# A change to a kernel

A Trainium2 kernel in raw Bass. Each change is traced through the code before it is run; then its result is given, and at the end why.

## The inputs

From the reference program:

~~~python
D_MODEL = 1024
BATCH = 1
SEQ = 256
DEPTH = 2
N_EVEN = (DEPTH + 1) // 2
N_ODD = DEPTH // 2
D_A = D_MODEL // 2
D_B = D_MODEL // 2
CONV_A = 31
CONV_B = 3
D_IN_EVEN = 2 * D_A + 3 * D_B
D_RNN = D_MODEL
RNN_BLOCK = 256
RNN_HEADS = D_RNN // RNN_BLOCK
CONV_C = 4
LRU_C = 8.0
N_EXPERTS = 16
N_EXPERT_GROUPS = 4
EXPERTS_PER_GROUP = N_EXPERTS // N_EXPERT_GROUPS
TOP_K = 2
D_EXPERT = D_MODEL
MOE_BLOCK = 128
LN_EPS = 1e-5
ALPHA = (2.0 * DEPTH) ** 0.25
BETA = (8.0 * DEPTH) ** -0.25
HEAD_DIM = 64
A_HEADS = 4
IDX_HEADS = 8
IDX_DIM = 64
DSA_TOPK_MAX = 256
DSA_IDX_SCALE = (IDX_HEADS ** -0.5) * (IDX_DIM ** -0.5)
B_HEADS = 4
MOBA_BLOCK = 256
MOBA_TOPK = 3
MOBA_Q_CHUNK = 64
C_HEADS = 8
Q_BLOCK = 128
D_FF = 2816
ROPE_THETA = 10000.0
RMS_EPS = 1e-6
A_WIDTH = A_HEADS * HEAD_DIM
B_WIDTH = B_HEADS * HEAD_DIM
C_WIDTH = C_HEADS * HEAD_DIM
MIX_WIDTH = A_WIDTH + B_WIDTH + C_WIDTH
IN_WIDTH = sum(IN_SIZES)
_drawn_inputs = setup_inputs
def setup_inputs(seed=0):
    out = dict(first_inputs(seed))
    for name, value in second_inputs(seed + 1).items():
        if name != "x":
            out[name + "_2"] = value
    return out
def setup_inputs(seed=0):
    import zlib
    import numpy as np
    out = dict(_drawn_inputs(seed))
    spreads = {}
    factors = {'even_a_ln_g': 2.682,
     'even_a_ln_b': 2.754,
     'odd_b_gate_a': 7.209,
     'odd_b_gate_x': 6.414,
     'a_q_norm_2': 6.952,
     'a_k_norm_2': 7.623,
     'b_q_norm_2': 7.714,
     'b_k_norm_2': 7.604,
     'c_q_norm_2': 6.119,
     'c_k_norm_2': 6.311}
    for name, (base, spread) in spreads.items():
        noise = np.random.default_rng([zlib.crc32(name.encode()), seed]).standard_normal(out[name].shape)
        drawn = base * np.exp(spread * noise) if base else spread * noise
        out[name] = __import__('jax').numpy.asarray(drawn.astype(out[name].dtype))
    for name, factor in factors.items():
        out[name] = (out[name] * factor).astype(out[name].dtype)
    return out
~~~

## The kernel

This version passes the check below. Parts that the changes do not touch are left out, as marked.

~~~python
from contextlib import ExitStack
import concourse.bass as bass
from concourse import mybir
ALU = mybir.AluOpType
ACT = mybir.ActivationFunctionType
AX = mybir.AxisListType.X
F32 = mybir.dt.float32
F32R = mybir.dt.float32r
I32 = mybir.dt.int32
P = 128
SEQ = 256
TB = SEQ // P
D = 1024
KC = D // P
SLOT = 2048
RAW_SLOTS = 6
SPLIT_SLOTS = 3
AHEAD = 3
DEPTH = 2
ALPHA = (2.0 * DEPTH) ** 0.25
LN_EPS = 1e-5
RMS_EPS = 1e-6
# ... lines 23 to 44 left out
D_FF = 2816
FF_COLS = 256
FF_GROUPS = D_FF // FF_COLS
FF_CHUNKS = 3 * FF_GROUPS
X_LAYERS = 5
HD = 64
IN_WIDTH = 3792
IN_COLS = 474
IN_GROUPS = IN_WIDTH // IN_COLS
# ... lines 54 to 71 left out
C_ODD_OUT = C_GATES + 2
C_LAYERS = C_ODD_OUT + KC
C_FFN1 = 0
C_MIX_IN = C_FFN1 + FF_CHUNKS
C_MIX_OUT = C_MIX_IN + 2 * IN_GROUPS
C_FFN2 = C_MIX_OUT + KC
# ... lines 78 to 91 left out
class N:
    def __init__(self, base, *terms):
        self.base, self.terms = base, terms
    def __add__(self, n):
        return N(self.base + n, *self.terms)
    def __sub__(self, n):
        return self + (-n)
    def times(self, m):
        return N(self.base * m, *[(r, k * m) for r, k in self.terms])
    def plus(self, reg, k):
        if isinstance(reg, int):
            return self + reg * k
        return N(self.base, *self.terms, (reg, k))
    @property
    def v(self):
        out = self.base
        for r, k in self.terms:
            out = r * k + out
        return out
# ... lines 111 to 116 left out
def build_program(nc, A, out):
    ctx = ExitStack()
    with ctx:
        base = (nc.sbuf_base + 63) // 64 * 64
        place = [base]
        def at(name, shape, dt=F32):
            cols = 1
            for s in shape[1:]:
                cols *= s
            t = nc.alloc_sbuf_tensor_at(name, shape, dt, offset=place[0])
            place[0] += (cols * 4 + 31) // 32 * 32
            assert place[0] <= nc.sbuf_usable_end, name
            return t
        def sem(name):
            return ctx.enter_context(nc.semaphore(name))
# ... lines 132 to 137 left out
        xT_hi = at("xT_hi", [P, KC, SEQ], F32R)
        xT_lo = at("xT_lo", [P, KC, SEQ], F32R)
# ... lines 140 to 153 left out
        lneps = at("lneps", [P, 1])
        rmeps = at("rmeps", [P, 1])
        onec = at("onec", [P, 1])
# ... lines 157 to 162 stand in the diff
        spt = at("spt", [P, 4, 8])
        head_gain = at("head_gain", [P, 6, HD])
        fb = at("fb", [P, C_HEADS])
# ... lines 166 to 223 left out
        xn = at("xn", [P, TB, D])
        sg = at("sg", [P, 2, 512])
        hb = at("hb", [P, 512])
        hT_hi = at("hT_hi", [P, 2, 2, SEQ], F32R)
        hT_lo = at("hT_lo", [P, 2, 2, SEQ], F32R)
        place[0] = region
        proj = at("proj", [P, TB, IN_WIDTH])
# ... lines 231 to 252 left out
        QKT_BYTES = 20 * SEQ * 4
        sq = nc.alloc_sbuf_tensor_at("sq", [P, TB, 16 * HD], F32, offset=after_qkt - QKT_BYTES)
        rt_d = nc.alloc_sbuf_tensor_at("rt_d", [P, TB, 9 * HD], F32, offset=after_qkt - QKT_BYTES + 8192)
        rt_p = nc.alloc_sbuf_tensor_at("rt_p", [P, TB, 9 * HD], F32, offset=after_qkt - QKT_BYTES + 12800)
        acc = ctx.enter_context(nc.psum_tensor("acc", [P, 4, 512], F32))
        W = ctx.enter_context(nc.psum_tensor("W", [P, 4, 512], F32))
        landed = [sem(f"landed{i}") for i in range(RAW_SLOTS)]
        hi_ready = sem("hi_ready")
        lo_ready = sem("lo_ready")
        used = sem("used")
        x_in = sem("x_in")
        small_in = sem("small_in")
        consts = sem("consts")
        ident_ok = sem("ident_ok")
        vec_ps = sem("vec_ps")
        vecs_ok = sem("vecs_ok")
        wr_ok = sem("wr_ok")
        xt_ps, xt_hi_s, xt_lo_s = sem("xt_ps"), sem("xt_hi_s"), sem("xt_lo_s")
        tm_act, tm_dve = sem("tm_act"), sem("tm_dve")
        ln_in = sem("ln_in")
        ln_mv, ln_std, ln_rs = sem("ln_mv"), sem("ln_std"), sem("ln_rs")
        ln_x1a, ln_x0, ln_x1 = sem("ln_x1a"), sem("ln_x0"), sem("ln_x1")
        x_ready = sem("x_ready")
        ev = {n: sem("ev_" + n) for n in ("pad", "sig", "a", "bx", "tp", "tr", "product", "summed", "conv", "back", "mv", "std", "an", "an_ps", "silu", "done")}
        od = {n: sem("od_" + n) for n in ("pad", "tp", "tr", "xc", "hi", "lo", "gates", "ri", "nla", "exp", "m2", "sqrt", "h", "out_hi", "done", "sp", "sp2")}
        rt = {n: sem("rt_" + n) for n in ("logitsT", "logits_sb", "logits", "max", "exp", "chosen", "ranks", "counts", "ready")}
# ... lines 279 to 285 stand in the diff
        ov = [{n: sem(f"ov{i}_" + n) for n in ("landed", "free", "tensor", "scalar", "vector")} for i in range(DEPTH)]
        stored = sem("stored")
        block = ctx.enter_context(nc.Block())
        def slot_of(c):
            return c.base % RAW_SLOTS
        def split_slot(c):
            return c.base % SPLIT_SLOTS
# ... lines 293 to 301 left out
        OV_STEPS = {"tensor": ("gathered", "turned", "hidden_turned", "added"),
                    "scalar": ("tokens", "choice", "gated", "out"),
                    "vector": ("pick", "hidden", "hidden_turned_back")}
        def ov_done(o, step, k):
            engine = next(n for n, steps in OV_STEPS.items() if step in steps)
            steps = OV_STEPS[engine]
# ... lines 308 to 327 left out
        def _(sp):
            def load(c, src, shape, after_moe=None):
                if after_moe is not None:
                    layer, i = after_moe
                    sp.wait_ge(moe_used, raw_freed(layer, i))
                if c.terms or c.base >= RAW_SLOTS:
                    sp.wait_ge(lo_ready, (c - (RAW_SLOTS - 1)).v)
                k, n = shape
                dst = raw[slot_of(c)][:, 0:k * n].rearrange("p (k n) -> p k n", k=k)
                sp.dma_start(dst, src).then_inc(landed[slot_of(c)], 16)
# ... lines 338 to 345 left out
            def out_projection(c0, w, order=range(KC)):
                for i, k in enumerate(order):
                    load(c0 + i, rows(w, k * P, 1, 0, D), (1, D))
# ... lines 349 to 379 left out
            def ffn(c0, l, which):
# ... lines 381 to 386 left out
                def first_after_moe(i):
                    if which == 1:
                        sp.wait_ge(moe_used, raw_freed(1, i))
# ... lines 390 to 418 left out
            sp.dma_start(x[:], A["x"].rearrange("a (b p) d -> p (a b) d", p=P)).then_inc(x_in, 16)
# ... lines 420 to 428 left out
            out_projection(N(C_ODD_OUT), A["odd_w_out"][0])
            moe(1, C_ODD_OUT + KC, (od["done"], 2))
            with sp.Fori(0, DEPTH) as l:
                c0 = N(C_LAYERS).plus(l, LAYER_CHUNKS)
                ffn(c0 + C_FFN1, l, 1)
                w_in = A["w_in_2"][bass.ds(l, 1)].rearrange("a k n -> (a k) n")
                w_out = A["w_out_2"][bass.ds(l, 1)].rearrange("a k n -> (a k) n")
# ... lines 436 to 444 stand in the diff
            def load_ln(i):
                which, layer = 1 + i % 2, i // 2
                pool.dma_start(lng[:], A[f"ln{which}_g"][layer].partition_broadcast(P)).then_inc(ln_in, 16)
# ... lines 448 to 450 left out
            g.affine_select(ident[:], ident[:], [[-1, P]], ALU.not_equal, 1.0, base=0, channel_multiplier=1)
# ... lines 452 to 480 left out
            def layer_norm(i):
# ... lines 482 to 487 left out
                if i + 1 < 2 * DEPTH:
                    pool.wait_ge(x_ready, i + 2)
                    load_ln(i + 1)
            pool.wait_ge(tm_act, EVEN_IN // 512)
            pool.wait_ge(tm_dve, EVEN_IN // 512)
# ... lines 493 to 498 left out
            with pool.Fori(0, DEPTH) as l:
                pool.wait_ge(x_ready, (N(X_LAYERS - 1, (l, 3))).v)
# ... lines 501 to 505 left out
                pool.wait_ge(tm_act, (N(9 + INDEX_GROUP + 1, (l, IN_GROUPS))).v)
                pool.wait_ge(tm_dve, (N(9 + INDEX_GROUP + 1, (l, IN_GROUPS))).v)
# ... lines 508 to 510 left out
        def _(act):
            s = nc.scalar
            def split(c, cols=SLOT, after_moe=None):
                if after_moe is not None:
                    act.wait_ge(moe_used, MOE_LAYER * (after_moe + 1))
                act.wait_ge(landed[slot_of(c)], landed_count(c).v)
                if c.terms or c.base >= SPLIT_SLOTS:
                    act.wait_ge(used, (c - (SPLIT_SLOTS - 1)).v)
                s.activation(w_hi[split_slot(c)][:, 0:cols], raw[slot_of(c)][:, 0:cols], ACT.Copy).then_inc(hi_ready, 1)
            def transposed(call, gain=None):
                for q in range(4):
                    act.wait_ge(xt_ps, (call.times(4) + (q + 1)).v)
                    if gain is None:
                        last = s.activation(xT_hi[:, 2 * q:2 * q + 2, :].rearrange("p a t -> p (a t)"), W[:, q, :], ACT.Copy)
                    else:
                        for kk in range(2):
                            last = s.activation(xT_hi[:, 2 * q + kk, :], W[:, q, kk * SEQ:(kk + 1) * SEQ], ACT.Copy,
                                                scale=gain(2 * q + kk))
                    last.then_inc(xt_hi_s, 1)
            def projection(c0, dst, groups, n):
                for j in range(groups):
                    split(c0 + (2 * j + AHEAD), n_after(c0 + (2 * j + AHEAD)))
                    act.wait_ge(used, (c0 + (2 * j + 2)).v)
                    s.activation(dst[:, 0, n * j:n * (j + 1)], W[:, (2 * j) % 4, 0:n], ACT.Copy).then_inc(tm_act, 1)
# ... lines 535 to 542 left out
            def layer_norm(i, c_next=None):
                if c_next is not None:
                    split(N(c_next), after_moe=i // 2)
                act.wait_ge(ln_mv, i + 1)
                s.activation(std[:], mv[:, :, 1], ACT.Sqrt, bias=lneps[:]).then_inc(ln_std, 1)
# ... lines 548 to 555 stand in the diff
            projection(N(C_EVEN_IN), u_even, EVEN_IN // 512, 512)
            for i, names in enumerate(VEC_SETS):
                n = sum(r for _, r in names)
                c0 = VEC_AT[names[0][0]]
                act.wait_ge(vec_ps, 1)
                last = s.activation(vecs[:, c0:c0 + n], acc[:, 1 + i, 0:n], ACT.Copy)
            last.then_inc(vecs_ok, 1)
            act.wait_ge(tm_dve, EVEN_IN // 512)
# ... lines 564 to 586 left out
            s.activation(std[:], mv[:, :, 1], ACT.Sqrt, bias=lneps[:]).then_inc(ev["std"], 1)
            for i in range(2):
# ... lines 589 to 591 left out
                for kk in range(2):
                    c = 2 * i + kk
                    last = s.activation(a2[:, c, :], W[:, 2 + i, kk * SEQ:(kk + 1) * SEQ], ACT.Silu,
                                        bias=vec("even_a_ln_b", c), scale=vec("even_a_ln_g", c))
            act.drain()
            s.activation(xT_hi[:, 0:4, :], a2[:], ACT.Copy).then_inc(ev["silu"], 1)
            def out_projection(c0):
                for k in range(KC):
                    split(c0 + (k + AHEAD), n_after(c0 + (k + AHEAD)) if k + AHEAD < KC else SLOT)
# ... lines 601 to 605 left out
            def softplus():
                act.wait_ge(od["sp"], 1)
# ... lines 608 to 637 left out
            def more_rounds(layer):
                o = ov[layer]
                with act.Fori(0, ROUNDS - 1) as r:
                    with act.Fori(0, NE) as e:
# ... lines 642 to 651 left out
                        s.activation(Y[:], W[:, 2, :], ACT.Copy, scale=gslot[:]).then_inc(o["scalar"], 1)
# ... lines 653 to 664 left out
            def mixed_hi(h, done, signal):
                act.wait_ge(od[done], h + 1)
                s.activation(xT_hi[:, 4 * h:4 * h + 4, :], xc[:, 4 * h:4 * h + 4, :], ACT.Copy).then_inc(od[signal], 1)
            def gates(i):
                act.wait_ge(od["gates"], i + 1)
                s.activation(lru_r[:, i, :], W[:, i % 4, 0:SEQ], ACT.Sigmoid, bias=vec("odd_b_gate_a", i))
                s.activation(lru_i[:, i, :], W[:, i % 4, SEQ:2 * SEQ], ACT.Sigmoid, bias=vec("odd_b_gate_x", i)).then_inc(od["ri"], 1)
            def decay(h):
# ... lines 673 to 677 left out
                s.activation(lru_t[:, own], lru_t[:, own], ACT.Sqrt).then_inc(od["sqrt"], 1)
# ... lines 679 to 691 left out
            split(N(C_ODD_OUT + AHEAD), D)
            split(N(C_ODD_OUT + 1 + AHEAD), D)
            mixed_hi(1, "h", "out_hi")
            tail(N(C_ODD_OUT), 2)
            layer_norm(2)
# ... lines 697 to 709 stand in the diff
            def ffn(c0, last):
                def silu(parity, consumed):
                    act.wait_ge(used, consumed.v)
                    s.activation(sg[:, parity, :], W[:, 2 * parity, :], ACT.Silu).then_inc(ff["sg"], 1)
                split(c0 + 3)
                silu(0, c0 + 1)
                split(c0 + 4)
                with act.Fori(0, (FF_GROUPS - 3) // 2) as i:
                    for t in range(2):
                        c = (c0 + (2 + 3 * t)).plus(i, 6)
                        split(c + 3)
                        silu(1 - t, c + 1)
                        split(c + 4)
                        split(c + 5)
                for t in range(2):
                    for k in range(3):
                        i = 2 + 3 * (FF_GROUPS - 3 + t) + k
                        if i + AHEAD < FF_CHUNKS or not last:
# ... lines 728 to 743 stand in the diff
                        heads = slice(NORM_FIRST[r], NORM_FIRST[r] + n)
                        if j == NORM_GROUP[r] + 1:
                            act.wait_ge(mx["ss"], (lay.times(3) + (r + 1)).v)
                            s.activation(hrs[:, :, heads], hsum[:, :, heads], ACT.Sqrt, bias=rmeps[:], scale=1.0 / HD).then_inc(mx["std"], 1)
                        if j == NORM_GROUP[r]:
                            act.drain()
                            act.wait_ge(tm_dve, N(9 + j + 1, (l, IN_GROUPS)).v)
                            s.activation(sq[:, :, 0:n * HD], proj[:, :, at0:at0 + n * HD], ACT.Square).then_inc(mx["sq"], 1)
# ... lines 752 to 754 left out
                s.activation(lft[:], lft[:], ACT.Ln, bias=onec[:]).then_inc(mx["ln"], 1)
                act.wait_ge(tm_dve, N(9 + IN_GROUPS, (l, IN_GROUPS)).v)
                s.activation(proj[:, :, CG:IN_WIDTH], proj[:, :, CG:IN_WIDTH], ACT.Sigmoid).then_inc(mx["cg"], 1)
# ... lines 758 to 760 left out
                s.activation(QK[:, :, 960:1024], QK[:, :, 896:960], ACT.Copy).then_inc(mx["dup"], 1)
                for i in range(0, 10, 2):
                    act.wait_ge(mx["qkt"], (lay.times(10) + (i + 1)).v)
                    s.activation(QKT[:, 2 * i:2 * i + 2, :], W[:, i % 4, :].rearrange("p (a t) -> p a t", a=2),
                                 ACT.Copy).then_inc(mx["qkta"], 1)
# ... lines 766 to 772 left out
                for u in range(8):
# ... lines 774 to 776 left out
                    for h in range(4):
                        s.activation(Sb[:, u % 2, h, 0:n], Sb[:, u % 2, h, 0:n], ACT.Exp, bias=amax[:, u, h:h + 1],
                                     accum_out=asum[:, u, h:h + 1])
                    act.drain().then_inc(mx["p"], 1)
                    act.wait_ge(mx["t"], (lay.times(8) + (u + 1)).v)
# ... lines 782 to 802 stand in the diff
            v = nc.vector
            def rest(c, cols=SLOT):
                dve.wait_ge(hi_ready, (c + 1).v)
                v.tensor_tensor(w_lo[split_slot(c)][:, 0:cols], raw[slot_of(c)][:, 0:cols],
                                w_hi[split_slot(c)][:, 0:cols].bitcast(F32), ALU.subtract).then_inc(lo_ready, 1)
# ... lines 808 to 812 left out
            def transposed(call, gain=None):
                for q in range(4):
                    dve.wait_ge(xt_hi_s, (call.times(4) + (q + 1)).v)
                    hi = xT_hi[:, 2 * q:2 * q + 2, :].rearrange("p a t -> p (a t)").bitcast(F32)
                    lo = xT_lo[:, 2 * q:2 * q + 2, :].rearrange("p a t -> p (a t)")
                    if gain is None:
                        last = v.tensor_tensor(lo, W[:, q, :], hi, ALU.subtract)
                    else:
                        for kk in range(2):
                            cols = slice(kk * SEQ, (kk + 1) * SEQ)
                            last = v.scalar_tensor_tensor(lo[:, cols], W[:, q, cols], gain(2 * q + kk), hi[:, cols],
                                                          ALU.mult, ALU.subtract)
                    last.then_inc(xt_lo_s, 1)
            def projection(c0, dst, groups, n):
                for j in range(groups):
                    rest(c0 + (2 * j + AHEAD), n_after(c0 + (2 * j + AHEAD)))
                    dve.wait_ge(used, (c0 + (2 * j + 2)).v)
                    v.tensor_copy(dst[:, 1, n * j:n * (j + 1)], W[:, (2 * j + 1) % 4, 0:n]).then_inc(tm_dve, 1)
# ... lines 831 to 834 left out
            def layer_norm(i, ready, count):
                dve.wait_ge(ready, count)
# ... lines 837 to 850 left out
                v.scalar_tensor_tensor(nmr[:], mv[:, :, 0], -1.0, rstd[:], ALU.mult, ALU.mult)
                v.drain().then_inc(ln_rs, 1)
                v.tensor_scalar(x[:, 0, :], x[:, 0, :], mv[:, 0, 0:1], rstd[:, 0:1], ALU.subtract, ALU.mult)
                v.drain()
                dve.wait_ge(ln_in, 32 * (i + 1))
                v.tensor_tensor(x[:, 0, :], x[:, 0, :], lng[:], ALU.mult)
                v.drain()
                v.tensor_tensor(x[:, 0, :], x[:, 0, :], lnb[:], ALU.add)
                v.drain().then_inc(ln_x0, 1)
                dve.wait_ge(ln_x1a, i + 1)
                v.tensor_tensor(x[:, 1, 512:], x[:, 1, 512:], lng[:, 512:], ALU.mult)
                v.drain()
# ... lines 863 to 868 stand in the diff
            v.memset(rmeps[:], RMS_EPS)
            v.memset(onec[:], 1.0)
            v.memset(aT[:, :, 0:CONV_A - 1], 0.0)
            v.memset(bxT[:, :, 0:CONV_B - 1], 0.0)
            v.drain().then_inc(ff["h"], 1)
            dve.sem_inc(ev["pad"], 1)
            dve.wait_ge(x_in, 16)
            dve.sem_inc(x_ready, 1)
# ... lines 877 to 913 left out
            v.tensor_tensor(xT_lo[:, 4:8, :], cb[:], xT_hi[:, 4:8, :].bitcast(F32), ALU.subtract).then_inc(ev["done"], 1)
# ... lines 915 to 1060 left out
            def convolve(h):
# ... lines 1062 to 1070 left out
                dve.sem_inc(od["xc"], 1)
            def remainder(h, rounded, signal):
                own = slice(4 * h, 4 * h + 4)
                dve.wait_ge(od[rounded], h + 1)
                v.tensor_tensor(xT_lo[:, own], xc[:, own], xT_hi[:, own].bitcast(F32), ALU.subtract).then_inc(od[signal], 1)
            def recurrence(h):
# ... lines 1077 to 1085 left out
                v.scalar_tensor_tensor(lru_t[:, own].rearrange("p a t -> p (a t)"), xc[:, own].rearrange("p a t -> p (a t)"), 1.0,
                                       lru_t[:, own].rearrange("p a t -> p (a t)"), ALU.add, ALU.mult).then_inc(od["m2"], 1)
# ... lines 1088 to 1105 left out
            rest(N(C_ODD_OUT + AHEAD), D)
            rest(N(C_ODD_OUT + 1 + AHEAD), D)
            remainder(1, "out_hi", "done")
            tail(N(C_ODD_OUT), 2)
# ... lines 1110 to 1133 stand in the diff
                    v.tensor_tensor(hb[:], W[:, 2 * parity + 1, :], sg[:, parity, :], ALU.mult)
                    v.drain().then_inc(ff["h"], 1)
                    hi, lo = (t[:, parity].rearrange("p a t -> p (a t)") for t in (hT_hi, hT_lo))
                    v.tensor_copy(hi, hb[:])
                    v.drain()
                    v.tensor_tensor(lo, hb[:], hi.bitcast(F32), ALU.subtract)
                    v.drain().then_inc(ff["hT"], 1)
                rest(c0 + 3)
                rest(c0 + 4)
                hidden(0, c0 + 2, sg0 + 1)
                with dve.Fori(0, (FF_GROUPS - 3) // 2) as i:
                    for t in range(2):
                        c = (c0 + (2 + 3 * t)).plus(i, 6)
                        rest(c + 3)
                        rest(c + 4)
                        hidden(1 - t, c + 2, (sg0 + (t + 2)).plus(i, 2))
                        rest(c + 5)
                for t in range(2):
                    for k in range(3):
                        i = 2 + 3 * (FF_GROUPS - 3 + t) + k
                        if i + AHEAD < FF_CHUNKS or not last:
# ... lines 1155 to 1161 stand in the diff
                def head_sums(r):
                    n = NORM_REGIONS[r][1]
                    dve.wait_ge(mx["sq"], (lay.times(3) + (r + 1)).v)
                    for b in range(TB):
                        last = v.tensor_reduce(hsum[:, b, NORM_FIRST[r]:NORM_FIRST[r] + n],
                                               sq[:, b, 0:n * HD].rearrange("p (h d) -> p h d", d=HD), AX, ALU.add)
                    last.then_inc(mx["ss"], 1)
                def normalise(r):
                    at0, n = NORM_REGIONS[r]
                    own = slice(NORM_FIRST[r], NORM_FIRST[r] + n)
                    dve.wait_ge(mx["std"], (lay.times(3) + (r + 1)).v)
# ... lines 1173 to 1185 left out
                for j in range(IN_GROUPS):
                    rest(c + (2 * j + 3), 4 * IN_COLS if 2 * j + 3 < 16 else D)
                    if j == 0:
                        dve.wait_ge(mx["in"], (lay + 1).times(112).v)
                        for i in (0, 2, 4):
                            v.tensor_scalar(head_gain[:, i, :], head_gain[:, i, :], QK_SCALE, None, ALU.mult)
                    for r in range(3):
# ... lines 1193 to 1199 stand in the diff
                        dve.wait_ge(tm_act, N(9 + j, (l, IN_GROUPS)).v)
                        for b in range(TB):
                            v.tensor_scalar(iws[:, b, :].rearrange("p (r a) -> p r a", r=2),
                                            proj[:, b, IW:BQ].rearrange("p (a r) -> p r a", r=2), DSA_IDX_SCALE, None, ALU.mult)
                    if j == IN_GROUPS - 1:
                        v.drain()
                        dve.wait_ge(tm_act, N(9 + j, (l, IN_GROUPS)).v)
# ... lines 1207 to 1223 left out
                v.tensor_tensor(nlf[:], lf[:], lft[:], ALU.add).then_inc(mx["nlf"], 1)
# ... lines 1225 to 1268 left out
                for u in range(8):
# ... lines 1270 to 1274 left out
                    bias = (dsa_bias if grp == 0 else causal)[:, b:b + 1, 0:n].to_broadcast([P, 2, n])
# ... lines 1276 to 1284 left out
                    if u < 6:
                        best_keys(u // 3, *((0, 3), (3, 6), (6, 8))[u % 3])
                        if u % 3 == 2:
# ... lines 1288 to 1312 stand in the diff
            def transposes(call, src, waits, first=None):
                def turn(q, b):
                    for kk in range(2):
                        k = 2 * q + kk
                        last = t.transpose(W[:, q, kk * SEQ + b * P:kk * SEQ + (b + 1) * P], src[:, b, k * P:(k + 1) * P], ident[:])
                    return last
                if first is not None:
                    pe.wait_ge(*first)
                    for q in range(4):
                        turn(q, 0)
                for sm, n in waits:
                    pe.wait_ge(sm, n)
                for q in range(4):
                    if first is None:
                        turn(q, 0)
                    turn(q, 1).then_inc(xt_ps, 1)
            def wait_xT(call, kc=KC - 1):
                if kc % 2 == 0 or kc == KC - 1:
                    pe.wait_ge(xt_lo_s, (call.times(4) + max(kc // 2 + 1, 2)).v)
# ... lines 1332 to 1335 left out
            def projection(c0, groups, n, before, call):
                for j in range(groups):
                    for half in range(2):
                        c = c0 + (2 * j + half)
                        pe.wait_ge(lo_ready, (c + 1).v)
                        if half == 0 and j >= 2:
                            pe.wait_ge(tm_act, (before + (j - 1)).v)
                            pe.wait_ge(tm_dve, (before + (j - 1)).v)
                        hi, lo = w_hi[split_slot(c)], w_lo[split_slot(c)]
                        for k in range(4):
                            kc = 4 * half + k
                            if j == 0:
                                wait_xT(call, kc)
                            for b in range(TB):
                                tok = slice(b * P, (b + 1) * P)
# ... lines 1351 to 1377 stand in the diff
            pe.wait_ge(consts, 1)
            pe.wait_ge(small_in, SMALL_LOADS * 16)
            for i, names in enumerate(VEC_SETS):
                n = sum(r for _, r in names)
                last = t.transpose(acc[:, 1 + i, 0:n], vrows[i][0:n, :], ident[0:n, 0:n])
            last.then_inc(vec_ps, 1)
            pe.wait_ge(tm_act, EVEN_IN // 512)
            pe.wait_ge(tm_dve, EVEN_IN // 512)
# ... lines 1386 to 1439 left out
            def halves(bank, stationary, kc, weights, at0):
# ... lines 1441 to 1534 left out
            pe.wait_ge(tm_act, 9)
            pe.wait_ge(tm_dve, 9)
# ... lines 1537 to 1548 left out
            for h in range(RNN_HEADS):
                if h % 2 == 0:
                    pe.wait_ge(od["lo"], h // 2 + 1)
                for jc in range(2):
# ... lines 1553 to 1555 left out
                    for part, c in enumerate((ga, gx)):
                        for ic in range(2):
                            cols = slice((2 * h + ic) * 256 + jc * P, (2 * h + ic) * 256 + (jc + 1) * P)
# ... lines 1559 to 1564 left out
            def ffn(c0, h0, call):
                def up(c, bank, first=False):
                    pe.wait_ge(lo_ready, (c + 1).v)
                    hi, lo = w_hi[split_slot(c)], w_lo[split_slot(c)]
                    for f in range(2):
                        for kc in range(KC):
                            if first and f == 0:
                                wait_xT(call, kc)
                            cols = slice(kc * FF_COLS + f * P, kc * FF_COLS + (f + 1) * P)
                            last = exact_w(W[:, bank, f * SEQ:(f + 1) * SEQ], hi[:, cols], lo[:, cols], kc)
                    last.then_inc(used, 1)
                def exact_w(out, hi, lo, kc):
                    t.matmul(out, hi, xT_hi[:, kc, :], start=(kc == 0), stop=False)
                    t.matmul(out, hi, xT_lo[:, kc, :], start=False, stop=False)
# ... lines 1579 to 1585 stand in the diff
                def group(c, j_par, n, first):
                    pe.wait_ge(ff["h"], n.v)
                    up(c, 2 * (1 - j_par))
                    up(c + 1, 2 * (1 - j_par) + 1)
                    down(c + 2, j_par, n, first, False)
                group(c0 + 2, 0, h0 + 1, True)
                group(c0 + 5, 1, h0 + 2, False)
                with pe.Fori(0, (FF_GROUPS - 3) // 2) as i:
                    for p in range(2):
                        group((c0 + (8 + 3 * p)).plus(i, 6), p, (h0 + (3 + p)).plus(i, 2), False)
                down(c0 + (FF_CHUNKS - 1), 0, h0 + FF_GROUPS, False, True)
            def mixer(l, c0):
# ... lines 1598 to 1645 left out
                for u in range(8):
# ... lines 1647 to 1661 left out
                    for i in range(4):
# ... lines 1663 to 1665 left out
                        for kb in range(b + 1):
                            last = t.matmul(acc[:, 2 + u % 2, i * HD:(i + 1) * HD], PT[:, i, kb * P:(kb + 1) * P], proj[:, kb, col:col + HD],
                                            start=(kb == 0), stop=(kb == b))
# ... lines 1669 to 1682 stand in the diff
SMALL_LOADS = 4 + sum(len(names) for names in VEC_SETS)
_OUT = (1, SEQ, D)
def kernel(**inputs):
# ... lines 1686 to 1699 left out
~~~

## The check

Each version is built for the chip and then run in the instruction-level simulator with its race detector on. The run must end, and the outputs must be finite and agree with the reference within bounds. A version can fail by a data race, a semaphore race, a deadlock, NaN or inf, wrong values, a read of memory that it has not written, or a refusal by the build. The simulator fills memory that was never written with NaN and refuses most reads of bytes that still belong to an earlier tile. The race detector takes semaphore waits and drains, with what follows from them, as order. Queue order serves between TensorE's matmuls and transposes, except in the row-tile case below; on another engine it does not order a compute instruction's write after an earlier compute instruction's read, whatever the distance. It also counts as data races, when nothing orders them, two engines on one PSUM bank and 32-partition quadrant, reads included; two matmuls from different row tiles of one tiling mode into one bank and quadrant; and two Pool instructions in which different Q7 cores both read or both write the same 16 partitions, the cores being counted from each operand's start partition. A wait on an engine's compute instruction covers its earlier compute instructions. Most reads of SBUF or PSUM bytes last written under another tensor's name are refused, padding included.

## Change 1, to the kernel above

~~~diff
--- before.py
+++ after.py
@@ -157,6 +157,7 @@
         stats = at("stats", [P, TB, 2, 6])
         mv = at("mv", [P, TB, 2])
         std = at("std", [P, TB])
+        squares = at("squares", [P, 4])
         rstd = at("rstd", [P, TB])
         nmr = at("nmr", [P, TB])
         sp8 = at("sp8", [P, 8])
@@ -279,7 +280,7 @@
         me = {n: sem("me_" + n) for n in ("pick", "ga", "xe", "pt", "pte", "sg", "h", "tr", "hT", "y", "sc")}
         moe_landed = [sem(f"moe_landed{i}") for i in range(MOE_SLOTS)]
         moe_used = sem("moe_used")
-        rm = {n: sem("rm_" + n) for n in ("ssa", "ssd", "std", "rs", "xa", "xd")}
+        rm = {n: sem("rm_" + n) for n in ("ssd", "std", "rs", "xa", "xd", "acc0", "x0", "x1a")}
         ff = {n: sem("ff_" + n) for n in ("sg", "h", "hT")}
         mx = {n: sem("mx_" + n) for n in ("in", "sq", "ss", "std", "ng", "qkp", "qkd", "dup", "qkt", "qkta", "qktd", "is", "relu",
                                           "bias", "z", "e", "ln", "nlf", "s", "sb", "p", "t", "te", "o", "at", "x", "cg", "ib")}
@@ -436,9 +437,12 @@
                 projection(c0 + C_MIX_IN, w_in, IN_GROUPS, IN_COLS)
                 out_projection(c0 + C_MIX_OUT, w_out)
                 ffn(c0 + C_FFN2, l, 2)
+            rows_out = out.rearrange("a (b p) d -> p (a b) d", p=P)
+            sp.wait_ge(rm["x0"], 1 + 3 * DEPTH)
+            sp.dma_start(rows_out[:, 0, :], x[:, 0, :]).then_inc(stored, 16)
             sp.wait_ge(x_ready, X_LAYERS + 3 * DEPTH)
-            sp.dma_start(out.rearrange("a (b p) d -> p (a b) d", p=P), x[:]).then_inc(stored, 16)
-            sp.wait_ge(stored, 16)
+            sp.dma_start(rows_out[:, 1, :], x[:, 1, :]).then_inc(stored, 16)
+            sp.wait_ge(stored, 32)
         @block.gpsimd
         def _(pool):
             g = nc.gpsimd
@@ -548,8 +552,8 @@
                 act.wait_ge(ln_rs, i + 1)
                 s.activation(x[:, 1, :], x[:, 1, :], ACT.Identity, bias=nmr[:, 1:2], scale=rstd[:, 1:2]).then_inc(ln_x1a, 1)
                 if c_next is not None:
-                    split(N(c_next + 1), after_moe=i // 2)
-                    split(N(c_next + 2), after_moe=i // 2)
+                    for k in range(1, AHEAD - 1 if c_next == C_LAYERS else AHEAD):
+                        split(N(c_next + k), after_moe=i // 2)
             transposed(N(0))
             for c in range(AHEAD):
                 split(N(c))
@@ -697,13 +701,23 @@
             experts(1)
             layer_norm(3, C_LAYERS)
             def rms(call):
-                act.wait_ge(x_ready, (call + X_LAYERS).v)
-                s.activation(xn[:, 0, :], x[:, 0, :], ACT.Square, accum_out=std[:, 0:1])
-                act.drain().then_inc(rm["ssa"], 1)
-                act.wait_ge(rm["ssd"], (call + 1).v)
-                s.activation(std[:], std[:], ACT.Sqrt, bias=rmeps[:], scale=1.0 / D).then_inc(rm["std"], 1)
+                s.activation(std[:, 0:1], onec[:], ACT.Sqrt)
+                act.wait_ge(rm["x0"], (call + 1).v)
+                s.activation(xn[:, 0, :], x[:, 0, :], ACT.Square, scale=D ** -0.5, accum_out=squares[:, 0:1])
+                act.wait_ge(rm["x1a"], (call + 1).v)
+                s.activation(xn[:, 1, 0:512], x[:, 1, 0:512], ACT.Square, scale=D ** -0.5, accum_out=squares[:, 1:2])
+                act.drain()
+                s.activation(std[:, 0:1], squares[:, 0:1], ACT.Sqrt, bias=rmeps[:])
+                act.wait_ge(rm["ssd"], N(call.base // 2 + 1, *[(r, 2) for r, _ in call.terms]).v)
+                s.activation(std[:, 1:2], squares[:, 1:2], ACT.Sqrt, bias=squares[:, 2:3]).then_inc(rm["std"], 1)
                 act.wait_ge(rm["rs"], (call + 1).v)
                 s.activation(xn[:, 0, :], x[:, 0, :], ACT.Copy, scale=rstd[:, 0:1]).then_inc(rm["xa"], 1)
+            def mean_squares(call):
+                act.wait_ge(x_ready, (call + X_LAYERS).v)
+                for b in range(TB):
+                    s.activation(sq[:, b, :], x[:, b, :], ACT.Square, scale=D ** -0.5, accum_out=squares[:, b:b + 1])
+                act.drain()
+                s.activation(std[:], squares[:, 0:TB], ACT.Sqrt, bias=rmeps[:]).then_inc(rm["std"], 1)
             def gain_of(name, l):
                 a = VEC_AT[name]
                 return lambda k: vecs[:, bass.ds(l * KC + (a + k), 1)]
@@ -728,16 +742,16 @@
                             split(c0 + (i + AHEAD))
                         if k == 0:
                             silu(1 - t, c0 + (i + 1))
-                if not last:
-                    split(c0 + (FF_CHUNKS - 1 + AHEAD))
             def mixer(l, c0):
                 lay = N(0, (l, 1))
                 c = c0 + C_MIX_IN
                 for j in range(IN_GROUPS):
                     split(c + (2 * j + 3), 4 * IN_COLS if 2 * j + 3 < 16 else D)
                     act.wait_ge(used, (c + (2 * j + 2)).v)
+                    if j == 0:
+                        act.wait_ge(rm["rs"], N(2, (l, 3)).v)
                     s.activation(proj[:, 0, IN_COLS * j:IN_COLS * (j + 1)], W[:, (2 * j) % 4, 0:IN_COLS],
-                                 ACT.Copy).then_inc(tm_act, 1)
+                                 ACT.Copy, scale=rstd[:, 0:1]).then_inc(tm_act, 1)
                     split(c + (2 * j + 4), 4 * IN_COLS if 2 * j + 4 < 16 else D)
                     for r in range(3):
                         at0, n = NORM_REGIONS[r]
@@ -782,21 +796,24 @@
                     s.activation(PT[:, :, 0:n], acc[:, 0:b + 1, :].rearrange("p a (h k) -> p (a h) k", k=n),
                                  ACT.Copy).then_inc(mx["te"], 1)
                 transposed(N(6, (l, 4)))
-                for k in range(KC):
+                for k in range(KC - 1):
                     split(c0 + (C_MIX_OUT + k + AHEAD), D if k + AHEAD < KC else SLOT)
             with act.Fori(0, DEPTH) as l:
                 c0 = N(C_LAYERS).plus(l, LAYER_CHUNKS)
                 rms(N(0, (l, 3)))
                 transposed(N(4, (l, 4)), gain_of("ffn1_norm_2", l))
+                split(c0 + (AHEAD - 1))
                 ffn(c0 + C_FFN1, False)
-                rms(N(1, (l, 3)))
                 transposed(N(5, (l, 4)), gain_of("mix_norm_2", l))
+                split(c0 + (C_FFN1 + FF_CHUNKS - 1 + AHEAD))
+                mean_squares(N(1, (l, 3)))
                 mixer(l, c0)
                 rms(N(2, (l, 3)))
                 transposed(N(7, (l, 4)), gain_of("ffn2_norm_2", l))
+                split(c0 + (C_MIX_OUT + KC - 1 + AHEAD))
                 ffn(c0 + C_FFN2, True)
                 with act.If(l < DEPTH - 1):
-                    for k in range(AHEAD):
+                    for k in range(AHEAD - 1):
                         split(c0 + (LAYER_CHUNKS + k))
         @block.vector
         def _(dve):
@@ -863,6 +880,9 @@
                 v.tensor_tensor(x[:, 1, 512:], x[:, 1, 512:], lnb[:, 512:], ALU.add)
                 v.drain()
                 dve.wait_ge(ln_x1, i + 1)
+                if i == 3:
+                    dve.sem_inc(rm["x0"], 1)
+                    dve.sem_inc(rm["x1a"], 1)
                 dve.sem_inc(x_ready, 1)
             v.memset(zeros[:].bitcast(F32), 0.0)
             v.memset(lneps[:], LN_EPS)
@@ -1110,24 +1130,29 @@
             layer_norm(2, used, C_ODD_OUT + KC)
             experts(1)
             layer_norm(3, me["sc"], 2 * NE)
-            def rms(call):
-                dve.wait_ge(x_ready, (call + X_LAYERS).v)
-                v.tensor_tensor_reduce(xn[:, 1, :], x[:, 1, :], x[:, 1, :], 1.0, 0.0, ALU.mult, ALU.add, std[:, 1:2])
-                v.drain().then_inc(rm["ssd"], 1)
+            def reciprocal_roots(call):
                 dve.wait_ge(rm["std"], (call + 1).v)
                 v.reciprocal(rstd[:], std[:])
                 v.drain().then_inc(rm["rs"], 1)
+            def rms(call):
+                dve.wait_ge(x_ready, (call + X_LAYERS).v)
+                v.tensor_tensor_reduce(xn[:, 1, 512:], x[:, 1, 512:], x[:, 1, 512:], 1.0 / D, RMS_EPS, ALU.mult, ALU.add, squares[:, 2:3])
+                v.drain().then_inc(rm["ssd"], 1)
+                reciprocal_roots(call)
                 v.tensor_scalar(xn[:, 1, :], x[:, 1, :], rstd[:, 1:2], None, ALU.mult).then_inc(rm["xd"], 1)
-            def add_to_x(count, scale):
+            def add_to_x(call, count, scale):
+                dve.wait_ge(rm["acc0"], call.v)
+                v.scalar_tensor_tensor(x[:, 0, :], acc[:, 0:2, :].rearrange("p a n -> p (a n)"), scale, x[:, 0, :], ALU.mult, ALU.add)
+                v.drain().then_inc(rm["x0"], 1)
                 dve.wait_ge(used, count.v)
-                for b in range(TB):
-                    v.scalar_tensor_tensor(x[:, b, :], acc[:, 2 * b:2 * b + 2, :].rearrange("p a n -> p (a n)"), scale,
-                                           x[:, b, :], ALU.mult, ALU.add)
+                v.scalar_tensor_tensor(x[:, 1, 0:512], acc[:, 2, :], scale, x[:, 1, 0:512], ALU.mult, ALU.add)
+                v.drain().then_inc(rm["x1a"], 1)
+                v.scalar_tensor_tensor(x[:, 1, 512:], acc[:, 3, :], scale, x[:, 1, 512:], ALU.mult, ALU.add)
                 v.drain().then_inc(x_ready, 1)
             def gain_of(name, l):
                 a = VEC_AT[name]
                 return lambda k: vecs[:, bass.ds(l * KC + (a + k), 1)]
-            def ffn(c0, sg0, last):
+            def ffn(c0, sg0, call, l, last):
                 def hidden(parity, consumed, n):
                     dve.wait_ge(used, consumed.v)
                     dve.wait_ge(ff["sg"], n.v)
@@ -1155,7 +1180,10 @@
                             rest(c0 + (i + AHEAD))
                         if k == 1:
                             hidden(1 - t, c0 + (i + 1), sg0 + (FF_GROUPS - 1 + t))
-                add_to_x(c0 + FF_CHUNKS, 0.5)
+                if last:
+                    with dve.If(l < DEPTH - 1):
+                        rest(c0 + FF_CHUNKS)
+                add_to_x(call, c0 + FF_CHUNKS, 0.5)
             def mixer(l, c0):
                 lay = N(0, (l, 1))
                 c = c0 + C_MIX_IN
@@ -1193,7 +1221,8 @@
                         if j == NORM_GROUP[r] + 1:
                             head_sums(r)
                     dve.wait_ge(used, (c + (2 * j + 2)).v)
-                    v.tensor_copy(proj[:, 1, IN_COLS * j:IN_COLS * (j + 1)], W[:, (2 * j + 1) % 4, 0:IN_COLS]).then_inc(tm_dve, 1)
+                    v.tensor_scalar(proj[:, 1, IN_COLS * j:IN_COLS * (j + 1)], W[:, (2 * j + 1) % 4, 0:IN_COLS], rstd[:, 1:2], None,
+                                    ALU.mult).then_inc(tm_dve, 1)
                     rest(c + (2 * j + 4), 4 * IN_COLS if 2 * j + 4 < 16 else D)
                     if j == INDEX_GROUP + 1:
                         v.drain()
@@ -1288,25 +1317,27 @@
                             chosen_bias(u // 3)
                 finish(7)
                 transposed(N(6, (l, 4)))
-                for k in range(KC - 1):
+                for k in range(KC - 2):
                     rest(c0 + (C_MIX_OUT + k + AHEAD), D if k + AHEAD < KC else SLOT)
-                add_to_x(c0 + (C_MIX_OUT + KC), 1.0)
+                add_to_x(N(2, (l, 3)), c0 + (C_MIX_OUT + KC), 1.0)
             with dve.Fori(0, DEPTH) as l:
                 c0 = N(C_LAYERS).plus(l, LAYER_CHUNKS)
                 rms(N(0, (l, 3)))
-                rest(c0)
+                with dve.If(l < 1):
+                    rest(c0)
+                transposed(N(4, (l, 4)), gain_of("ffn1_norm_2", l))
                 rest(c0 + 1)
-                transposed(N(4, (l, 4)), gain_of("ffn1_norm_2", l))
                 rest(c0 + 2)
-                ffn(c0 + C_FFN1, N(0, (l, 2 * FF_GROUPS)), False)
-                rms(N(1, (l, 3)))
+                ffn(c0 + C_FFN1, N(0, (l, 2 * FF_GROUPS)), N(1, (l, 3)), l, False)
+                transposed(N(5, (l, 4)), gain_of("mix_norm_2", l))
                 rest(c0 + (C_FFN1 + FF_CHUNKS - 1 + AHEAD))
-                transposed(N(5, (l, 4)), gain_of("mix_norm_2", l))
+                reciprocal_roots(N(1, (l, 3)))
                 mixer(l, c0)
                 rms(N(2, (l, 3)))
+                transposed(N(7, (l, 4)), gain_of("ffn2_norm_2", l))
+                rest(c0 + (C_MIX_OUT + KC - 2 + AHEAD))
                 rest(c0 + (C_MIX_OUT + KC - 1 + AHEAD))
-                transposed(N(7, (l, 4)), gain_of("ffn2_norm_2", l))
-                ffn(c0 + C_FFN2, N(FF_GROUPS, (l, 2 * FF_GROUPS)), True)
+                ffn(c0 + C_FFN2, N(FF_GROUPS, (l, 2 * FF_GROUPS)), N(3, (l, 3)), l, True)
         @block.tensor
         def _(pe):
             t = nc.tensor
@@ -1351,27 +1382,30 @@
                                 last = exact(W[:, (2 * j + b) % 4, 0:n], xT_hi[:, kc, tok], xT_lo[:, kc, tok],
                                              hi[:, k * n:(k + 1) * n], lo[:, k * n:(k + 1) * n], kc == 0, kc == KC - 1)
                         last.then_inc(used, 1)
-            def into_acc(c, kn, a_hi, a_lo, first, final):
+            def into_acc(c, kn, a_hi, a_lo, first, final, ends=False):
                 pe.wait_ge(lo_ready, (c + 1).v)
                 hi, lo = w_hi[split_slot(c)], w_lo[split_slot(c)]
-                for k in range(kn):
-                    for b in range(TB):
-                        tok = slice(b * P, (b + 1) * P)
-                        st, sp_ = first and k == 0, final and k == kn - 1
-                        for n in range(2):
-                            cols = slice(k * D + 512 * n, k * D + 512 * (n + 1))
-                            t.matmul(acc[:, 2 * b + n, :], a_hi(k)[:, tok], hi[:, cols], start=st, stop=False)
-                            t.matmul(acc[:, 2 * b + n, :], a_hi(k)[:, tok], lo[:, cols], start=False, stop=False)
-                        for n in range(2):
-                            cols = slice(k * D + 512 * n, k * D + 512 * (n + 1))
-                            last = t.matmul(acc[:, 2 * b + n, :], a_lo(k)[:, tok], hi[:, cols], start=False, stop=sp_)
+                steps = [(k, b) for b in range(TB) for k in range(kn)] if final else [(k, b) for k in range(kn) for b in range(TB)]
+                for k, b in steps:
+                    tok = slice(b * P, (b + 1) * P)
+                    st, sp_ = first and k == 0, final and k == kn - 1
+                    for n in range(2):
+                        cols = slice(k * D + 512 * n, k * D + 512 * (n + 1))
+                        t.matmul(acc[:, 2 * b + n, :], a_hi(k)[:, tok], hi[:, cols], start=st, stop=False)
+                        t.matmul(acc[:, 2 * b + n, :], a_hi(k)[:, tok], lo[:, cols], start=False, stop=False)
+                    for n in range(2):
+                        cols = slice(k * D + 512 * n, k * D + 512 * (n + 1))
+                        last = t.matmul(acc[:, 2 * b + n, :], a_lo(k)[:, tok], hi[:, cols], start=False, stop=sp_)
+                    if ends and (k, b) == (kn - 1, 0):
+                        last.then_inc(rm["acc0"], 1)
                 last.then_inc(used, 1)
-            def out_projection(c0, halves=()):
+            def out_projection(c0, halves=(), ends=False):
                 for kc in range(KC):
                     if kc % 4 == 0:
                         for sm in halves:
                             pe.wait_ge(sm, kc // 4 + 1)
-                    into_acc(c0 + kc, 1, lambda k: xT_hi[:, kc, :], lambda k: xT_lo[:, kc, :], kc == 0, kc == KC - 1)
+                    into_acc(c0 + kc, 1, lambda k: xT_hi[:, kc, :], lambda k: xT_lo[:, kc, :], kc == 0, kc == KC - 1,
+                             ends and kc == KC - 1)
             pe.wait_ge(ident_ok, 1)
             transposes(N(0), x, ((x_ready, 1),))
             projection(N(C_EVEN_IN), EVEN_IN // 512, 512, N(0), N(0))
@@ -1579,7 +1613,7 @@
                     return t.matmul(out, lo, xT_hi[:, kc, :], start=False, stop=(kc == KC - 1))
                 def down(c, parity, n, first, final):
                     pe.wait_ge(ff["hT"], n.v)
-                    into_acc(c, 2, lambda k: hT_hi[:, parity, k, :], lambda k: hT_lo[:, parity, k, :], first, final)
+                    into_acc(c, 2, lambda k: hT_hi[:, parity, k, :], lambda k: hT_lo[:, parity, k, :], first, final, final)
                 up(c0, 0, True)
                 up(c0 + 1, 1)
                 first = True
@@ -1669,14 +1703,15 @@
                     last.then_inc(mx["o"], 1)
                 transposes(N(6, (l, 4)), attn, ((mx["at"], (lay + 1).times(8).v), (mx["cg"], (lay + 1).v)))
                 wait_xT(N(6, (l, 4)))
-                out_projection(c0 + C_MIX_OUT)
+                out_projection(c0 + C_MIX_OUT, ends=True)
             with pe.Fori(0, DEPTH) as l:
                 c0 = N(C_LAYERS).plus(l, LAYER_CHUNKS)
                 def norm(call):
-                    transposes(N(4 + call, (l, 4)), xn, ((rm["xd"], N(min(call, 2) + 1, (l, 3)).v),), (rm["xa"], N(min(call, 2) + 1, (l, 3)).v))
+                    n = N(min(call, 1) + 1, (l, 2)).v
+                    transposes(N(4 + call, (l, 4)), xn, ((rm["xd"], n),), (rm["xa"], n))
                 norm(0)
                 ffn(c0 + C_FFN1, N(0, (l, 2 * FF_GROUPS)), N(4, (l, 4)))
-                norm(1)
+                transposes(N(5, (l, 4)), x, ((x_ready, N(X_LAYERS + 1, (l, 3)).v),), (rm["x0"], N(2, (l, 3)).v))
                 mixer(l, c0)
                 norm(3)
                 ffn(c0 + C_FFN2, N(FF_GROUPS, (l, 2 * FF_GROUPS)), N(7, (l, 4)))
~~~

### Trace

1. The hunks in order.
   - New SBUF tensor `squares` [P,4], 16 bytes padded to 32. Semaphore `ssa` goes; `acc0`, `x0`, `x1a` come.
   - SP stores the output in two DMAs, the first gated by `x0`.
   - `layer_norm(3, C_LAYERS)` splits two chunks ahead, not three.
   - Act `rms` is rewritten; `mean_squares` is new and uses `sq` as scratch.
   - Chunk splits and rests move behind `transposed`.
   - Projection evacuations are scaled by `rstd`.
   - DVE gains `reciprocal_roots` and a three-part `add_to_x`; layer norm 3 increments `x0` and `x1a`.
   - PE `into_acc` runs b-outer when final and increments `acc0`; the mixer norm transposes `x` instead of `xn`.

2. Semaphore counts.
   - `x0` and `x1a` start at 1 from layer norm 3 and gain 3 per layer. `rms(N(0,(l,3)))` waits 3l+1 and `rms(N(2))` waits 3l+3, which is after ffn1 and the mixer. PE waits `x0` 3l+2 and `x_ready` 6+3l before transposing `x`. SP waits 7 and 11. All match.
   - `acc0`: one from ffn1's final down, one from the mixer's last `out_projection` chunk, one from ffn2. The waits are 3l+1, 3l+2, 3l+3.
   - `ssd` now counts two per layer: base 0 gives 1+2l and base 2 gives 2+2l. `xa` and `xd`: `min(call, 1) + 1` gives 1 and 2, plus 2l.
   - `std` and `rs` still count three per layer. The mixer's `N(2,(l,3))` is the second.

3. Does `acc0` fire too early? In ffn's final down kn=2, so steps run (0,0),(1,0),(0,1),(1,1) and the increment sits on (1,0)'s last matmul. Banks 0 and 1 then have all their terms; PE matmuls complete in program order, as the Trainium skill's TensorE page states. With kn=1 the steps are (0,0),(0,1). DVE then reads `acc[:, 0:2, :]` while PE writes banks 2 and 3, so no bank is shared. Banks 2 and 3 are read only after `used`.

4. Can PE overwrite W or acc while they are read? Transposes of call 5 start after `x0`. That follows the last `hidden` on DVE, which had waited `ff["sg"]` from Act's last silu, so W is free. The second half waits `x_ready`, which follows DVE's acc reads. Later acc writers follow that wait or `xd`.

5. Act `rms`, line by line. The dummy `s.activation(std[:, 0:1], onec[:], ACT.Sqrt)` comes before any wait. Is DVE still reading `std`? The preceding reciprocal ended in `ln_rs`, or in `rs` (mixer j=0, or the end of `rms`), and Act waited on it each time. The dummy and the real write of `std[:, 0:1]` have `act.drain()` between them. `squares` columns 0 and 1 are written before that drain and read after it. Column 2 is DVE's, drained into `ssd`, and Act waits on it. The increment on the `std[:, 1:2]` write also covers the earlier column.

6. `xn` scratch. Act writes `xn[:, 1, 0:512]` and DVE later writes all of `xn[:, 1, :]`; DVE passes `rm["std"]` first, which is after Act's drain. DVE's own scratch half has its drain. Act's second write of `xn[:, 0, :]` has the drain and `rs` before it. `xn` shares bytes with `proj`: in `rms(N(2))` the gate is `x0`, behind `acc0` from the last out-projection chunk, which PE issues after its value matmuls and after waiting for `at` and `cg`. Some mixer readers of `proj` are left out.

7. Arithmetic. Square with scale 1/32 accumulates the mean contribution. DVE uses 1/D with RMS_EPS as the starting value in the slot that held 0.0. Row 1 is sqrt(first half + second half + eps) and row 0 takes `rmeps`. In the mixer norm the gain is applied per channel in `transposed`, and `rstd` per token after the matmul. W's partitions are tokens there, because `xT_hi[:, kc, tok]` is stationary, so `rstd[:, b:b+1]` is the right scalar. Row 0 goes to Act and row 1 to DVE, as the blocks do.

8. `mean_squares` writes `sq[:, b, :]`, 1024 columns against 16*HD = 1024. It lies on the QKT bytes, disjoint from `rt_d` at +8192. Their last PE readers belong to the previous layer, ahead of `x_ready`. The scratch is never read; the mixer rewrites `sq` after a drain before `head_sums`. Act's reads of `x` precede `std`, which DVE waits for before the mixer adds into `x`.

9. `rstd` readiness and reuse. DVE drains the reciprocal into `rs`; Act waits at j=0 and later j follow. DVE's own reads come after its drain. The next write of `rstd` in `rms(N(2))` follows `std`, which Act raises after its evacuations.

10. Does moving splits deadlock?
   - Layer entry: chunks c0 and c0+1 are split in advance, c0+2 after `transposed`. DVE at l=0 rests c0, transposes, then rests c0+1 and c0+2. At l=1 c0 was rested inside ffn2 under `If(l < DEPTH - 1)`: 33+16+8+33 = 90 chunks per layer, so `c0 + FF_CHUNKS` there is the next layer's c0.
   - That rest stands before `add_to_x`. Act's split of the chunk waits `used` up to chunk c-3, the one after it up to c-2; neither needs the final down c-1, nor `add_to_x`.
   - Ffn1's tail: the loop ends at chunk 34 and chunk 35 comes after `transposed` on both engines. Act then runs `mean_squares`, DVE waits `std`, and Act waits `rs` only inside the mixer. The order is acyclic.
   - Mixer tail: Act splits through MIX_OUT+9, then +10 after call 7. DVE rests through +8, then +9 and +10. Every chunk appears once, in order, at full SLOT width. PE's out projection needs only +7.
   - SP's loads wait `lo_ready` five chunks back, which these delays still reach. 90 is a multiple of 6 and 3, so slots agree.

11. Remaining `x` hazards. Act reads row 0 and the first half of row 1 while DVE writes other columns. DVE's next write of `x[:, 0, :]` follows `acc0`, hence PE's waits on `xa` and `xd` or its own transposes of `x`. The output DMA of row 0 runs beside row 1 writes only. The two DMAs share `stored`, but the only wait is for the full 32.

12. Legality: scale and bias columns are [P,1], and the DVE copy became `tensor_scalar` with one PSUM tensor input. Space grows by 32 bytes.

13. Weighing: no fault found. The riskiest access is DVE reading acc banks 0 and 1 while PE finishes banks 2 and 3; `dve.wait_ge(rm["acc0"], call.v)` with the b-outer order closes it. The residue is left-out mixer readers. The forecast is a pass.

Verdict before the run: it passes the check (chance of passing: 85 in 100).

### Result

The version passed the check. It also gave the right result on a Trainium2 chip.

## Why change 1 passed

A near version failed with a data race:

~~~text
RaceCondition: Single-core race (core 0)
WRITE(xn_154) without proper synchronization with prior op READ(lng_92) which is Pool instruction #50, but this WRITE is only synchronized with Pool instructions through #47.
Prior Instruction I-1955 :  PL TensorTensor wait:S[ln_in]>=128 out=[dt.float32@x_61_set+1024:[[2048, 128], [1, 512]]] in=[dt.float32@x_61_set+1024:[[2048, 128], [1, 512]], dt.float32@lng_92_set:[[1024, 128], [1, 512]]] op=AluOpType.mult 
[cut]
~~~

From that version to this one:

~~~diff
--- before.py
+++ after.py
@@ -875,13 +875,12 @@
                 v.tensor_tensor(x[:, 0, :], x[:, 0, :], lnb[:], ALU.add)
                 v.drain().then_inc(ln_x0, 1)
+                dve.wait_ge(ln_x1a, i + 1)
+                v.tensor_tensor(x[:, 1, 512:], x[:, 1, 512:], lng[:, 512:], ALU.mult)
+                v.drain()
+                v.tensor_tensor(x[:, 1, 512:], x[:, 1, 512:], lnb[:, 512:], ALU.add)
+                v.drain()
+                dve.wait_ge(ln_x1, i + 1)
                 if i == 3:
                     dve.sem_inc(rm["x0"], 1)
-                dve.wait_ge(ln_x1a, i + 1)
-                v.tensor_tensor(x[:, 1, 512:], x[:, 1, 512:], lng[:, 512:], ALU.mult)
-                v.drain()
-                v.tensor_tensor(x[:, 1, 512:], x[:, 1, 512:], lnb[:, 512:], ALU.add)
-                v.drain()
-                dve.wait_ge(ln_x1, i + 1)
-                if i == 3:
                     dve.sem_inc(rm["x1a"], 1)
                 dve.sem_inc(x_ready, 1)
~~~

The place most easily broken is the hand-over from `layer_norm(3, C_LAYERS)` to the first `rms`. Act no longer waits `x_ready` there. It waits `rm["x0"]` and then writes scratch into `xn[:, 0, :]`, and the message shows that an `xn` write clashes with a read of `lng`. The placement line of `lng` and the offset at which `xn` starts are left out, so the overlay rests on the message.

The line that keeps it right is `dve.wait_ge(ln_x1, i + 1)`: in this version both `sem_inc`s follow it. Before the change, Act's wait on `x_ready`, raised after the same line, gave this order.

The near version raised `rm["x0"]` earlier, right after `ln_x0`, leaving only `x1a` behind the `ln_x1` wait. The prior op is Pool's TensorTensor I-1955, with `ln_in` at 128 = 32·4, so i = 3. It multiplies 512 columns of `x[:, 1]` by `lng`. The message does not name the writing instruction; it is likely Act's first Square into `xn[:, 0, :]`, ordered with Pool only through #47 while the read is #50.

The deciding rule, from the check and the message: a write over bytes another engine still reads needs a wait covering that read. A half of `x` being finished does not release `lng`.

The trace in hindsight. Step 13 decided it through the `acc0` order, which the code supports, but the trace never considered `lng` under `xn`. Step 6 names only `proj` as sharing bytes, and step 2 counts the `x0` increments without asking what they follow.

Two statements in step 10 are false. "five chunks back": `lo_ready` at c−5 means chunk c−6 is rested, six back. "at full SLOT width": mixer output chunks up to +7 use D = 1024, and input chunks 3 to 15 use 4·474 = 1896.

Step 6 rests partly on left-out mixer readers, and step 10's 90 on a layer total whose definition is not printed; the pass settles both for the simulator.

To carry over. When a wait on a whole-tensor signal is replaced by an earlier wait on one half, list every buffer the released engine writes next, scratch included, and find the wait that covers the last reader of any bytes laid under it.
